# A change to a kernel

A Trainium2 kernel in raw Bass. Each change is traced through the code before it is run; then its result is given, and at the end why.

## The inputs

From the reference program:

~~~python
D_MODEL = 1024
BATCH = 1
SEQ = 256
DEPTH = 2
CHUNK = 64
N_A = DEPTH // 2
N_B = DEPTH - N_A
N_DENSE = (DEPTH + 1) // 2
N_MOE = DEPTH // 2
GMLP_CHUNK = 128
A_FFN = 6 * D_MODEL
A_HALF = A_FFN // 2
A_GROUPS = 8
A_GROUP_DIM = A_HALF // A_GROUPS
B_HEAD_DIM = 64
B_HEADS = D_MODEL // B_HEAD_DIM
Q_BLOCK = 128
D_FF = ((8 * D_MODEL // 3 + 255) // 256) * 256
N_EXPERTS = 8
TOP_K = 2
D_EXPERT = 7 * D_MODEL // 2
RMS_EPS = 1e-6
NEG_INF = -1e30
HEAD_DIM = 64
ROT_DIM = HEAD_DIM // 4
ROPE_THETA = 500000.0
DIL_GROUPS = ((128, 1), (512, 4), (2048, 16))
HEADS_PER_DIL_GROUP = 2
N_HEADS_A = len(DIL_GROUPS) * HEADS_PER_DIL_GROUP
N_HEADS_B = 6
N_HEADS_M = 4
MOBA_BLOCK = 256
MOBA_TOPK = 3
MOBA_Q_CHUNK = 32
N_MEM = 256
D_FF_2 = 4 * D_MODEL
N_BRANCH = 3
WIDTH_A = N_HEADS_A * HEAD_DIM
WIDTH_A_OUT = HEADS_PER_DIL_GROUP * HEAD_DIM
WIDTH_B = N_HEADS_B * HEAD_DIM
WIDTH_M = N_HEADS_M * HEAD_DIM
D_IN = 3 * WIDTH_A + 3 * WIDTH_B + WIDTH_M + N_BRANCH * D_MODEL
def setup_inputs(seed=0):
    out = dict(first_inputs(seed))
    for name, value in second_inputs(seed + 1).items():
        if name != "x":
            out[name + "_2"] = value
    return out
def setup_inputs(seed=0):
    import zlib
    import numpy as np
    out = dict(_drawn_inputs(seed))
    spreads = {}
    factors = {'a_v_norm_g': 3.173,
     'kv_norm_g': 8.0,
     'kv_b_f': 3.658,
     'k_norm_g': 3.925,
     'b_norm_g': 4.478,
     'q_norm_g': 8.0,
     'norm_mix_2': 3.945,
     'norm_mem_2': 8.0}
    for name, (base, spread) in spreads.items():
        noise = np.random.default_rng([zlib.crc32(name.encode()), seed]).standard_normal(out[name].shape)
        drawn = base * np.exp(spread * noise) if base else spread * noise
        out[name] = jnp.asarray(drawn.astype(out[name].dtype))
    for name, factor in factors.items():
        out[name] = (out[name] * factor).astype(out[name].dtype)
    return out
~~~

## The kernel

This version passes the check below. Parts that the changes do not touch are left out, as marked.

~~~python
# ... lines 1 to 3 stand in the diff
F32 = mybir.dt.float32
F32R = mybir.dt.float32r
BF16 = mybir.dt.bfloat16
I32 = mybir.dt.int32
U32 = mybir.dt.uint32
ALU = mybir.AluOpType
ACT = mybir.ActivationFunctionType
AX = mybir.AxisListType
P = 128
S = 256
NT = S // P
D = 1024
KC = D // P
BANK = 512
EPS = 1e-6
DEPTH = 2
HD = 64
# ... lines 21 to 23 left out
NA = A_HALF // BANK
D_FF = 2816
NF = D_FF // 256
HEADS = D // HD
N_EXP = 8
D_EXP = 3584
NS = D_EXP // BANK
SLOTS = P
# ... lines 32 to 45 left out
N_MASK = 6
# ... lines 47 to 50 left out
G_K, G_Q, G_BF, G_L = 48, 49, 50, 51
N_SML = G_L + DEPTH * 3 * KC
GATES = [0, 1, 4, 5, 2, 3]
QKVG = [("kv", 0), ("kv", 1), ("bi", 0), ("bi", 1), ("kv", 2), ("kv", 3), ("bi", 2), ("bi", 3)]
def unit_numbers():
    first, layer = [], []
    two = lambda *k: [(*k, 0), (*k, 1)]
# ... lines 58 to 99 left out
T_NUM, T_BANK, T_PREV = {}, {}, {}
def number_fills():
    last = [None, None]
    for where, keys in (("first", T_FIRST), ("layer", T_LAYER)):
# ... lines 104 to 114 left out
H_NUM = {k: n for n, k in enumerate(H_FIRST + H_LAYER)}
N_HL = len(H_LAYER)
PROJ = {k: n for n, k in enumerate([("av", c) for c in range(NA)] + QKVG + [("in", c) for c in range(NQ)] + [("mk", 0)]
                                   + [("in", NQ + c) for c in GATES])}
N_PL = NQ + NG + 1
HID = {k: n for n, k in enumerate([("au", c) for c in range(NA)] + [("fu", c) for c in range(NF)]
                                  + [("mu", c) for c in range(NU)])}
NORMS = {k: n for n, k in enumerate(["A", "V", "F", "KV", "K", "Q", "M", "X", "Mem", "U"])}
LATE = {k: n for n, k in enumerate(["A", "F", "KV", "M", "X", "Mem", "U"])}
XRS = {k: n for n, k in enumerate(["O0", "O", "M", "Y0", "Y"])}
H_STAGE = {k: n for n, k in enumerate(["A", "F", "B", "X", "U"])}
def expert_units():
    keys = [("up", 0, j) for j in range(4)]
    for s in range(1, NS):
        keys += [("up", s, j) for j in range(4)] + [("dn", s - 1, i) for i in range(2)]
    return keys + [("dn", NS - 1, i) for i in range(2)]
EXPERT = expert_units()
N_EU = len(EXPERT)
EU = {k: n for n, k in enumerate(EXPERT)}
assert N_EU % RING == 0 and N_EU % E_RAW == 0
E_SCAT = 4
CAUSAL, NEAR, D4, D4OFF, D16, D16OFF = range(N_MASK)
def items_first():
    out = []
    for t in range(NT):
        n = 8 // (t + 1)
        for h0 in range(0, HEADS, n):
            out.append((t, [(h, [(h, h // 2, kt, ("v", h), CAUSAL if kt == t else None, h) for kt in range(t + 1)])
                            for h in range(h0, h0 + n)]))
    return out
def items_layer():
    out = []
    for t in range(NT):
        a = []
        for hh in range(H_A):
            tiles = []
            for g, (diag, off) in enumerate(((CAUSAL, NEAR), (D4, D4OFF), (D16, D16OFF))):
                head = 2 * g + hh
                tiles += [(head, head // 2, kt, ("a", head), diag if kt == t else off, None) for kt in range(t + 1)]
            a.append((hh, tiles))
        b = [(H_A + H_M + h, [(6 + h, 3 + h // 2, kt, ("b", h), CAUSAL if kt == t else None, None) for kt in range(t + 1)])
             for h in range(H_B)]
        m = [(H_A + h, [(12 + h, 6 + h // 2, kt, ("m", h), None, None) for kt in range(NT)])
             for h in range(H_M)]
        if t == 0:
            out += [(t, a), (t, b)]
        else:
            out += [(t, a[0:1]), (t, a[1:2]), (t, b[0:3]), (t, b[3:6])]
        out.append((t, m))
    return out
ITEMS1, ITEMS2 = items_first(), items_layer()
BESIDE1 = [[0], [1], [2], [3], [4, 6], [5], [7]]
AHEAD1 = [("bi", 2, 0), ("bi", 2, 0), ("bi", 2, 1), ("bi", 2, 1), ("bi", 3, 0), None, None]
BESIDE2 = [[6, 7], [8, 9], [10, 11], [12, 13], [14, 15], [16, 17], [18, 19], [20], [21]]
N_I1, N_I2 = len(ITEMS1), len(ITEMS2)
def program(nc, x, mem, cst_d, masks_d, sml_d, gv_d, gm_d, gfin_d, a_w_spatial, kv_f, m_w_router, w_first, w_expert,
            w_layer, out):
    ctx = ExitStack()
    with ctx:
        def sb(name, shape, dt=F32):
            return ctx.enter_context(nc.sbuf_tensor(name, shape, dt))
        def sem(name):
            return ctx.enter_context(nc.semaphore(name))
        raw = sb("raw", [P, RING, UNIT])
        w_hi = sb("w_hi", [P, RING, UNIT], F32R)
        w_lo = sb("w_lo", [P, RING, UNIT], F32R)
        h = sb("h", [P, NT, D])
        xr = sb("xr", [P, NT, D])
        x_hi = sb("x_hi", [P, KC, S], F32R)
        x_lo = sb("x_lo", [P, KC, S], F32R)
        t_hi = sb("t_hi", [P, KC, S], F32R)
        t_lo = sb("t_lo", [P, KC, S], F32R)
# ... lines 187 to 193 stand in the diff
        identb = sb("identb", [P, P], BF16)
        maskb = sb("maskb", [P, N_MASK, P], BF16)
        wf = sb("wf", [P, KC, HEADS])
        wr = sb("wr", [P, KC, N_EXP])
        wr2 = sb("wr2", [P, KC, 2 * N_EXP], F32R)
        ss = sb("ss", [P, NT])
        var = sb("var", [P, 2 * HEADS])
        sd = sb("sd", [P, 2 * HEADS])
        rs = sb("rs", [P, 2 * HEADS])
        rsn = sb("rsn", [P, len(LATE), NT])
        ssv = sb("ssv", [P, NT, NA])
        nmx = sb("nmx", [P, 2, 8])
        sums = sb("sums", [P, NT, HEADS])
        rsum = sb("rsum", [P, NT, HEADS])
        npass_i = sb("npass_i", [P, 1], I32)
# ... lines 209 to 213 left out
        ones2 = cst[:, C_ONES:C_ONES + S]
# ... lines 215 to 227 left out
        sel = slab(5).rearrange("p (h j) -> p h j", h=HEADS)
# ... lines 229 to 231 left out
        ncum = sq_t[:, 1, 0:S]
# ... lines 233 to 251 left out
        km = qkv[:, :, NQ * BANK:NQ * BANK + 2 * W_M]
# ... lines 253 to 256 left out
        Y = ctx.enter_context(nc.psum_tensor("Y", [P, 4, BANK], F32))
        U = ctx.enter_context(nc.psum_tensor("U", [P, 2, BANK], F32))
        T = ctx.enter_context(nc.psum_tensor("T", [P, 2, BANK], F32))
        logit_bank = Y[:, 0:2, :].rearrange("p a n -> p (a n)")
        o_bank = T[:, :, :].rearrange("p a n -> p (a n)")
        p_sb = gu[:, :, :].rearrange("p a n -> p (a n)")
        pT_sb = pr[:, :, :].rearrange("p a n -> p (a n)")
        def pair(n):
            return [U[:, t, :] for t in range(NT)] if n % 2 == 0 else [Y[:, t, :] for t in range(NT)]
        side = [Y[:, NT + t, :] for t in range(NT)]
        def branch_banks(br):
            return {0: [Y[:, 0, :], Y[:, 1, :]], 2: [U[:, 0, :], U[:, 1, :]], 1: [Y[:, 2, :], Y[:, 3, :]]}[br]
        def hid_banks(key):
            return pair(1 if key[1] == 1 else 0)
        def gate_unit(b):
            return ("in", NQ + GATES[b // 2]), b % 2
        s_const = sem("s_const")
        s_x = sem("s_x")
        s_mask = sem("s_mask")
        s_wsp = sem("s_wsp")
        s_gv = sem("s_gv")
        s_wf = sem("s_wf")
        s_wr = sem("s_wr")
# ... lines 280 to 286 stand in the diff
        lo_ready = sem("lo_ready")
        unit_used = sem("unit_used")
        t_filled = sem("t_filled")
        t_split = sem("t_split")
        t_done = sem("t_done")
        n_var = sem("n_var")
# ... lines 293 to 309 left out
        mx_ready = sem("mx_ready")
        p_ready = sem("p_ready")
        p_turned = sem("p_turned")
        pT_a = sem("pT_a")
        pT_v = sem("pT_v")
# ... lines 315 to 402 left out
        def _(sp):
            sp.dma_start(h[:, :, :], x.rearrange("b (t p) d -> p (b t) d", p=P)).then_inc(s_x, 16)
            sp.dma_start(cst[:, :], cst_d).then_inc(s_const, 16)
            sp.dma_start(sml[:, :], sml_d).then_inc(s_const, 16)
# ... lines 407 to 411 left out
            sp.sem_inc(e_lo, E_RAW)
# ... lines 413 to 426 left out
            for l in range(DEPTH):
                for u in range(N_FIRST, N_FIRST + N_LAYER):
                    if u == N_FIRST + RING:
                        sp.wait_ge(h_done, h_no("X", 1, l))
# ... lines 431 to 435 left out
                sp.dma_start(out[0, t * P:(t + 1) * P, :], xr[:, t, :]).then_inc(s_out, 16)
            sp.wait_ge(s_out, NT * 16)
        @block.gpsimd
        def _(pool):
            pool.dma_start(mask_f, masks_d).then_inc(s_mask, 16)
            pool.dma_start(ws, a_w_spatial[0].rearrange("g i j -> i g j")).then_inc(s_wsp, 16)
# ... lines 442 to 448 stand in the diff
            pool.dma_start(gfin, gfin_d.partition_broadcast(P)).then_inc(s_gfin, 16)
        @block.scalar
        def _(act):
            at = [0]
            def hi(u, l=None):
                s = unit_slot(u)
                n = LANDED[u]
                act.wait_ge(loaded[s], n if l is None else l * (N_LAYER // RING * 16) + n)
                if u >= RING:
                    n = u + 1 - RING
                    act.wait_ge(unit_used, n if l is None else l * N_LAYER + n)
                act.activation(w_hi[:, s, :], raw[:, s, :], ACT.Copy).then_inc(hi_ready, 1)
            def ahead(key, l=None):
                end = N_FIRST if l is None else N_FIRST + N_LAYER
# ... lines 463 to 470 left out
            def split_rows(name, dest, gain, l=None, groups=4, start=0):
                for g in range(start, groups):
                    act.wait_ge(t_filled, filled((name, g), l))
                    b = T_BANK[name, g]
                    t, k0, tok = token_tile(g)
                    if gain is None:
                        last = act.activation(dest[:, k0:k0 + 4, tok], T[:, b, :].rearrange("p (k n) -> p k n", k=4), ACT.Copy)
# ... lines 478 to 505 left out
            def mlp(name, dname, n_chunks, chunks, per, func, norm, l=None, beside=None):
                width = BANK if chunks == 4 else 256
                hidden((name, 0), func, norm, l, width)
                if beside is not None:
# ... lines 510 to 519 left out
            def split_hidden(key, chunks, l=None):
                buf = key[1] % 2
                for b in range(chunks // 2):
# ... lines 523 to 525 left out
                    act.activation(d.rearrange("p k n -> p (k n)"), T[:, T_BANK[k], :], ACT.Copy).then_inc(t_split, 1)
            def split_o0(dest, chunks, l=None):
                act.wait_ge(o0_turned, 1 if l is None else l + 2)
                for g in range(2):
                    k = slice(4 * g, min(4 * g + 4, chunks))
                    n = k.stop - k.start
                    act.activation(dest[:, k, 0:P], Y[:, g, 0:n * P].rearrange("p (k n) -> p k n", k=n),
                                   ACT.Copy).then_inc(o0_hi, 1)
            def softmax(items, beside, l=None):
                beside(-1)
                for i in range(-1, len(items)):
                    if i >= 0:
                        beside(i)
                        pT_copy(i, l)
                    if i + 1 == len(items):
                        split_o0(*((x_hi, KC) if l is None else (t_hi, 6)), l)
                    if i + 1 == len(items):
                        break
                    t, outs = items[i + 1]
                    act.wait_ge(mx_ready, item_no(i + 1, l))
                    at_col = 0
                    for j, (o, tiles) in enumerate(outs):
                        w = len(tiles) * P
                        last = act.activation(p_sb[:, at_col:at_col + w], logit_bank[:, at_col:at_col + w], ACT.Exp,
                                              bias=nmx[:, (i + 1) % 2, j:j + 1], accum_out=sums[:, t, o:o + 1])
                        at_col += w
                    last.then_inc(p_ready, 1)
            def pT_copy(i, l):
                act.wait_ge(p_turned, item_no(i, l))
                act.activation(pT_sb[:, 0:BANK], U[:, 0, :], ACT.Copy).then_inc(pT_a, 1)
            act.wait_ge(s_const, 32)
            split_rows("nA", x_hi, gains(G_A), groups=2)
            hi(0)
            at[0] = 1
            split_rows("nA", x_hi, gains(G_A), start=2)
            ahead(("av", 0, 0))
            root("A", NT)
            for c in range(NA):
                evac(("av", c), lambda t: v_a[:, t, c * BANK:(c + 1) * BANK], ACT.Gelu, pair(c), "A")
            root("V", NT)
            def spatial():
                for j in range(1, NT * A_GROUPS, 2):
                    t, g = j // A_GROUPS, j % A_GROUPS
                    act.wait_ge(t_filled, filled(("sp", j)))
                    act.activation(v_a[:, t, g * A_GD:(g + 1) * A_GD], T[:, T_BANK["sp", j], 0:A_GD], ACT.Identity,
                                   bias=sml[:, G_BT + g:G_BT + g + 1]).then_inc(sp_a, 1)
# ... lines 572 to 577 left out
            def evac_part(key, banks):
                name, c = key
                dest = {"kv": (k_t, v_t), "bi": (q_t, gate_t)}[name][c // 2]
                evac(key, lambda t: dest[:, t, c % 2 * BANK:(c % 2 + 1) * BANK],
                     ACT.Sigmoid if name == "bi" and c >= 2 else ACT.Copy, banks, "KV")
            evac_part(QKVG[0], pair(0))
# ... lines 584 to 595 left out
            act.activation(fe[0:HEADS, :], fa[0:HEADS, :], ACT.Exp).then_inc(f_e, 1)
            evac_part(("kv", 2), side)
            act.wait_ge(f_z, 2)
            act.activation(fe[0:HEADS, :], fa[0:HEADS, :], ACT.Ln).then_inc(f_e, 1)
# ... lines 600 to 611 left out
            act.activation(gate_t[:, 1, BANK:2 * BANK], side[1], ACT.Sigmoid, scale=late("KV", 1)).then_inc(proj_out, 1)
# ... lines 613 to 616 left out
            act.activation(gw[:, :, 1:2], gw[:, :, 0:1], ACT.Exp).then_inc(r_exp, 1)
            act.wait_ge(unit_used, N_FIRST)
            act.sem_inc(e_used, RING)
            def gather_hi(b, n):
                act.wait_ge(e_gath, n)
                act.activation(x_hi[:, 4 * b:4 * b + 4, 0:SLOTS], Y[:, 3 - b, :].rearrange("p (k n) -> p k n", k=4),
                               ACT.Copy).then_inc(e_ghi, 1)
# ... lines 624 to 628 left out
            with act.Fori(0, npass) as ps:
                g0 = act.snap(ps * (2 * (N_EXP + 1)))
                with act.Fori(0, N_EXP) as e:
# ... lines 632 to 637 left out
                    def e_hi_next():
# ... lines 639 to 642 left out
                        act.activation(w_hi[:, s, :], e_raw(k), ACT.Copy).then_inc(e_hi, 1)
# ... lines 644 to 653 left out
                    for s in range(NS):
# ... lines 655 to 658 left out
                        act.activation(gu[:, 0, :], U[:, 0, :], ACT.Silu).then_inc(e_silu, 1)
# ... lines 660 to 662 left out
                        act.activation(t_hi[:, 4 * (s % 2):4 * (s % 2) + 4, 0:SLOTS],
                                       T[:, s % 2, :].rearrange("p (k n) -> p k n", k=4), ACT.Copy).then_inc(e_thi, 1)
# ... lines 665 to 670 left out
            for l in range(DEPTH):
# ... lines 672 to 705 left out
                act.activation(t_hi[:, 0:4, P:S], T[:, 0, :].rearrange("p (k n) -> p k n", k=4), ACT.Copy).then_inc(t_split, 1)
                act.wait_ge(t_filled, filled(("oT2", 3), l))
                act.activation(t_hi[:, 4:6, P:S], T[:, 1, 0:S].rearrange("p (k n) -> p k n", k=2), ACT.Copy).then_inc(t_split, 1)
# ... lines 709 to 717 left out
            for t in range(NT):
                act.wait_ge(n_var, norm_no("X") + DEPTH * 3 + t)
                act.activation(sd[:, t:t + 1], var[:, t:t + 1], ACT.Sqrt).then_inc(n_sd, 1)
        @block.vector
        def _(dve):
# ... lines 723 to 728 left out
            def lo(u, l=None):
                s = unit_slot(u)
                dve.wait_ge(hi_ready, u + 1 if l is None else l * N_LAYER + (u + 1))
# ... lines 732 to 737 left out
            def row_scale(src, key, l=None):
# ... lines 739 to 742 left out
                dve.tensor_scalar(var[:, 0:NT], ss[:, 0:NT], 1.0 / D, EPS, ALU.mult, ALU.add).then_inc(n_var, 1)
# ... lines 744 to 757 left out
            def split_rows(name, hi_d, lo_d, gain, l=None, groups=4, start=0):
                for g in range(start, groups):
                    dve.wait_ge(t_split, split((name, g), l))
                    b = T_BANK[name, g]
                    t, k0, tok = token_tile(g)
# ... lines 763 to 770 left out
                    last.then_inc(t_done, 1)
# ... lines 772 to 805 left out
            def split_hidden(key, chunks, l=None):
                buf = key[1] % 2
                for b in range(chunks // 2):
                    k = (*key, b) if chunks == 4 else key
                    dve.wait_ge(t_split, split(k, l))
                    sl = slice(4 * buf + 2 * b, 4 * buf + 2 * b + 2)
                    dve.tensor_tensor(t_lo[:, sl, :].rearrange("p k n -> p (k n)"), T[:, T_BANK[k], :],
                                      t_hi[:, sl, :].rearrange("p k n -> p (k n)").bitcast(F32),
                                      ALU.subtract).then_inc(t_done, 1)
# ... lines 815 to 824 left out
            def add_tile(t):
                for n in range(2):
                    hs = h[:, t, n * BANK:(n + 1) * BANK]
                    last = dve.tensor_tensor(hs, hs, Y[:, 2 * t + n, :], ALU.add)
                return last
            def after_h(stage, l=None):
                dve.wait_ge(h_done, h_no(stage, NT - 1, l))
            def softmax(items, beside, finish, l=None):
                for i in range(-1, len(items)):
                    if i >= 0:
                        n = sum(len(o[1]) for o in items[i][1]) * P
                        dve.wait_ge(p_turned, item_no(i, l))
                        dve.tensor_copy(pT_sb[:, BANK:n], U[:, 1, 0:n - BANK]).then_inc(pT_v, 1)
                    if i + 1 < len(items):
                        outs = items[i + 1][1]
                        w = len(outs[0][1]) * P
                        dve.wait_ge(l_filled, item_no(i + 1, l))
                        dve.tensor_reduce(nmx[:, (i + 1) % 2, 0:len(outs)],
                                          logit_bank[:, 0:len(outs) * w].rearrange("p (o w) -> p o w", w=w),
                                          AX.X, ALU.max, negate=True).then_inc(mx_ready, 1)
                    beside(i)
                    if i + 1 == len(items):
                        split_o0(*((x_hi, x_lo, KC) if l is None else (t_hi, t_lo, 6)), l)
                    if i >= 0 and (i + 1 == len(items) or items[i + 1][0] != items[i][0]):
                        dve.wait_ge(pv_done, item_no(i, l))
                        finish(items[i][0])
            def over_sums(t, n):
                order(dve.reciprocal(rsum[:, t, 0:n], sums[:, t, 0:n]))
                return dve.tensor_tensor(xr[:, t, 0:n * HD].rearrange("p (o d) -> p o d", d=HD),
                                         o_bank[:, 0:n * HD].rearrange("p (o d) -> p o d", d=HD),
                                         rsum[:, t, 0:n].unsqueeze(2).to_broadcast([P, n, HD]), ALU.mult)
# ... lines 856 to 864 left out
            dve.tensor_copy(identb[:, :], ident).then_inc(s_bf, 1)
            dve.tensor_copy(maskb[:, :, :].rearrange("p m n -> p (m n)"), mask_f).then_inc(s_bf, 1)
            dve.wait_ge(s_bf, 2)
            for c in range(NA):
                ahead(("av", c, 1))
                if c == 1:
                    for i in range(2):
                        dve.wait_ge(t_filled, filled(("wsT", i)))
                        dve.tensor_copy(wsT[:, 4 * i:4 * i + 4, :].rearrange("p g n -> p (g n)"),
                                        T[:, T_BANK["wsT", i], :]).then_inc(t_done, 1)
                    dve.wait_ge(t_done, filled(("wsT", 1)))
# ... lines 876 to 888 left out
            dve.tensor_scalar(var[:, 0:NT], ss[:, :], 1.0 / A_HALF, EPS, ALU.mult, ALU.add).then_inc(n_var, 1)
            inverse(NT, "V")
            for t in range(NT):
                dve.tensor_scalar(wsr[:, t, :, :].rearrange("p g i -> p (g i)"), wsT[:, :, :].rearrange("p g i -> p (g i)"),
                                  rs[:, t:t + 1], None, ALU.mult).then_inc(v_ready, 1)
            ahead(("au", 0, 1))
            for j in range(0, NT * A_GROUPS, 2):
                t, g = j // A_GROUPS, j % A_GROUPS
                dve.wait_ge(t_filled, filled(("sp", j)))
                dve.tensor_scalar(v_a[:, t, g * A_GD:(g + 1) * A_GD], T[:, T_BANK["sp", j], 0:A_GD],
                                  sml[:, G_BT + g:G_BT + g + 1], None, ALU.add).then_inc(sp_v, 1)
            dve.wait_ge(sp_v, A_GROUPS * NT // 2)
            dve.wait_ge(sp_a, A_GROUPS * NT // 2)
            dve.sem_inc(t_done, NT * A_GROUPS)
# ... lines 903 to 920 left out
            def head_norm(rows, key, after):
# ... lines 922 to 926 left out
                dve.tensor_scalar(var[:, :], var[:, :], 1.0 / HD, EPS, ALU.mult, ALU.add).then_inc(n_var, 1)
                ahead(after)
                inverse(2 * HEADS, key)
                for t in range(NT):
                    r3 = rows[:, t, :].rearrange("p (o d) -> p o d", d=HD)
                    last = dve.tensor_tensor(r3, r3, rs[:, t * HEADS:(t + 1) * HEADS].unsqueeze(2).to_broadcast([P, HEADS, HD]),
                                             ALU.mult)
# ... lines 934 to 946 left out
            order(dve.tensor_copy(fe[0:HEADS, :], T[0:HEADS, 0, S:2 * S]))
            dve.tensor_tensor(fz[0:HEADS, :], T[0:HEADS, 0, 0:S], fe[0:HEADS, :], ALU.mult).then_inc(t_done, 1)
            dve.wait_ge(t_done, filled(("fT", 0)))
            order(dve.tensor_scalar(fz[0:HEADS, :], fz[0:HEADS, :], sml[0:HEADS, G_BF:G_BF + 1], None, ALU.add))
            order(dve.tensor_scalar(fe[0:HEADS, :], fz[0:HEADS, :], -1.0, None, ALU.mult))
            dve.tensor_tensor(fa[0:HEADS, :], fe[0:HEADS, :], fz[0:HEADS, :], ALU.min).then_inc(f_z, 1)
            ahead(("kv", 2, 1))
            dve.wait_ge(f_e, 1)
            dve.tensor_scalar(fa[0:HEADS, :], fe[0:HEADS, :], 1.0, None, ALU.add).then_inc(f_z, 1)
            for g in range(4):
                dve.wait_ge(t_filled, filled(("kT", g)))
                dve.tensor_scalar(kT[:, 2 * g:2 * g + 2, :].rearrange("p k n -> p (k n)"), T[:, T_BANK["kT", g], :],
                                  sml[:, G_K:G_K + 1], None, ALU.mult).then_inc(t_done, 1)
            dve.wait_ge(f_e, 2)
# ... lines 961 to 975 stand in the diff
            def finish1(t):
                over_sums(t, HEADS).then_inc(o_done, 1)
            def beside1(i):
                if AHEAD1[i + 1]:
                    ahead(AHEAD1[i + 1])
                if i == N_I1 - 2:
# ... lines 982 to 996 left out
            for t in range(NT):
                last = dve.scalar_tensor_tensor(xr[:, t, :], h[:, t, :], late("M", t), gm_b, ALU.mult, ALU.mult)
            last.then_inc(xr_ready, 1)
            dve.wait_ge(r_logits, 1)
            order(dve.tensor_copy(lg, U[:, :, N_EXP:2 * N_EXP]))
            order(dve.tensor_tensor(lg, U[:, :, 0:N_EXP], lg, ALU.add))
# ... lines 1003 to 1054 left out
            with dve.Fori(0, npass) as ps:
                dispatch(0)
                with dve.Fori(0, N_EXP) as e:
# ... lines 1058 to 1075 left out
                    for s in range(NS):
                        e_ahead(EU["up", s, 3])
                        dve.wait_ge(e_silu, step0 + (s + 1))
                        dve.tensor_tensor(pr[:, 0, :], gu[:, 0, :], U[:, 1, :], ALU.mult).then_inc(e_hid, 1)
# ... lines 1080 to 1088 left out
                        if s == 2:
                            dve.wait_ge(e_turn, n + 1)
                            dve.tensor_copy(comb, Y[:, 2, 0:S]).then_inc(e_comb, 1)
# ... lines 1092 to 1095 left out
            for l in range(DEPTH):
# ... lines 1097 to 1115 left out
                row_scale(h, "X", l)
# ... lines 1117 to 1124 left out
                for t in range(NT):
                    heads = qkv[:, t, 0:6 * W_A].rearrange("p (g z) -> p g z", g=2)[:, :, 0:2 * W_A]\
                        .rearrange("p g (h d) -> p g h d", d=HD)
                    x1, x2 = heads[:, :, :, 0:ROT], heads[:, :, :, ROT:2 * ROT]
                    shape = [P, 2, 12, ROT]
                    cs = cst[:, C_COS + t * ROT:C_COS + (t + 1) * ROT].unsqueeze(1).unsqueeze(1).to_broadcast(shape)
                    sn = cst[:, C_SIN + t * ROT:C_SIN + (t + 1) * ROT].unsqueeze(1).unsqueeze(1).to_broadcast(shape)
                    for f, (a, b) in enumerate(((x1, cs), (x2, sn), (x2, cs), (x1, sn))):
                        last = dve.tensor_tensor(rot[:, f], a, b, ALU.mult)
# ... lines 1134 to 1136 left out
                    if t == 0:
                        order(last)
                last.then_inc(v_ready, 1)
                def ahead_gate(b):
                    key, hf = gate_unit(b)
                    ahead((*key, hf), l)
# ... lines 1143 to 1154 stand in the diff
                    dve.tensor_copy(kT[:, 2 * g:2 * g + 2, :].rearrange("p k n -> p (k n)"),
                                    T[:, T_BANK["kT2", g], :]).then_inc(t_done, 1)
                ahead_gate(2)
                def finish2(t):
                    over_sums(t, H_A + H_B + H_M).then_inc(o_done, 1)
                softmax(ITEMS2, lambda i: ahead_gate(min(4 + i, 10)), finish2, l)
                for g, n in ((2, 4), (3, 2)):
                    dve.wait_ge(t_split, split(("oT2", g), l))
                    k = slice(4 * (g - 2), 4 * (g - 2) + n)
                    dve.tensor_tensor(t_lo[:, k, P:S], T[:, g % 2, 0:n * P].rearrange("p (k n) -> p k n", k=n),
                                      t_hi[:, k, P:S].bitcast(F32), ALU.subtract).then_inc(t_done, 1)
                def gate_branch(br, t, src):
                    for n in range(2):
                        gs = gat[:, t, br * D + n * BANK:br * D + (n + 1) * BANK]
                        last = dve.tensor_tensor(gs, gs, src(t, n), ALU.mult)
# ... lines 1170 to 1203 left out
            for t in range(NT):
# ... lines 1205 to 1207 left out
                dve.wait_ge(h_done, h_no("X", t, DEPTH))
# ... lines 1209 to 1211 left out
                dve.tensor_scalar(var[:, one], ss[:, one], 1.0 / D, EPS, ALU.mult, ALU.add).then_inc(n_var, 1)
                dve.wait_ge(n_sd, norm_no("X") + DEPTH * 3 + t)
# ... lines 1214 to 1216 left out
                dve.scalar_tensor_tensor(xr[:, t, :], h[:, t, :], rs[:, one], gfin, ALU.mult, ALU.mult).then_inc(xr_ready, 1)
        @block.tensor
        def _(pe):
# ... lines 1220 to 1228 left out
            def up_moved(key, banks, name, rows, ready, l=None):
                for t, hf in ((0, 0), (0, 1), (1, 0), (1, 1)):
# ... lines 1231 to 1234 left out
                    pe.wait_ge(t_done, filled((name, 2 * t + hf), l))
# ... lines 1236 to 1243 left out
            def up_tile(key, hf, t, banks, a_hi, a_lo):
                s = unit_slot(UNITS[(*key, hf)])
                for q in range(4):
                    kc = 4 * hf + q
                    w = slice(q * BANK, (q + 1) * BANK)
                    tok = slice(t * P, (t + 1) * P)
# ... lines 1250 to 1269 left out
            def down_tile(key, t, a_hi, a_lo, first, final):
                s = unit_slot(UNITS[key])
                tok = slice(t * P, (t + 1) * P)
# ... lines 1273 to 1295 left out
            def out_moved(key, turned, rows, ready, between, l=None, beside_first=False):
                part = lambda i: (x_hi[:, 2 * i:2 * i + 2, :], x_lo[:, 2 * i:2 * i + 2, :])
                for t, i in ((0, 0), (0, 1), (1, 0), (1, 1)):
# ... lines 1299 to 1303 left out
                    if t == 1 or not beside_first:
                        pe.wait_ge(t_done, filled((turned, 2 * t), l))
# ... lines 1306 to 1308 left out
                pe.wait_ge(t_done, filled((turned, 3), l))
                down_last_two([(key, 2), (key, 3)], [part(2), part(3)], between, l)
            def fill(key, l=None):
                prev = T_PREV[key]
                if prev is not None:
                    pe.wait_ge(t_done, filled(prev, l))
                return T[:, T_BANK[key], :]
            def turn_rows(name, rows, l=None, groups=4, start=0):
                for g in range(start, groups):
                    bank = fill((name, g), l)
                    t, k0, tok = token_tile(g)
# ... lines 1320 to 1337 left out
            def mlp(name, dname, n_chunks, chunks, per, between, l=None, moved=None):
                def downs(c, units):
                    last_fill = (name, c, chunks // 2 - 1) if chunks == 4 else (name, c)
                    pe.wait_ge(t_done, filled(last_fill, l))
# ... lines 1342 to 1364 left out
                pe.wait_ge(t_done, filled((name, c, 1) if chunks == 4 else (name, c), l))
# ... lines 1366 to 1368 left out
            def spatial():
                for j in range(NT * A_GROUPS):
# ... lines 1371 to 1374 left out
                    else:
                        pe.wait_ge((sp_v, sp_a)[j % 2], j // 2)
                        bank = T[:, T_BANK["sp", j], :]
                    pe.matmul(bank[:, 0:A_GD], wsr[:, t, g, :], v_a[:, t, g * A_GD:(g + 1) * A_GD], start=True, stop=True)\
                        .then_inc(t_filled, 1)
            def turn_o0(chunks, l=None):
                pe.wait_ge(*((xr_ready, xr_no("O0")) if l is None else (o_done, o_no(0, l))))
                for c in range(chunks):
                    last = pe.transpose(Y[:, c // 4, c % 4 * P:(c % 4 + 1) * P], xr[:, 0, c * P:(c + 1) * P], ident)
                last.then_inc(o0_turned, 1)
            def softmax(items, value, beside, l=None):
# ... lines 1386 to 1403 stand in the diff
                for i in range(len(items)):
                    t, outs = items[i]
                    pe.wait_ge(p_ready, item_no(i, l))
                    n = sum(len(tiles) for _, tiles in outs)
                    for j in range(n):
                        last = pe.transpose(U[:, j // 4, j % 4 * P:(j % 4 + 1) * P], p_sb[:, j * P:(j + 1) * P], ident)
                    last.then_inc(p_turned, 1)
                    if i + 1 < len(items):
                        logits(i + 1)
                    else:
                        turn_o0(KC if l is None else 6, l)
                    beside(i)
                    pe.wait_ge(pT_a, item_no(i, l))
                    pe.wait_ge(pT_v, item_no(i, l))
                    if i >= 1 and items[i - 1][0] != t:
                        pe.wait_ge(o_done, o_no(t - 1, l))
                    j = 0
                    for o, tiles in outs:
                        for m, tile in enumerate(tiles):
                            last = pe.matmul(o_bank[:, o * HD:(o + 1) * HD], pT_sb[:, j * P:(j + 1) * P], value(tile),
                                             start=m == 0, stop=m == len(tiles) - 1)
# ... lines 1425 to 1429 left out
            pe.wait_ge(t_done, filled(("nA", 3)))
# ... lines 1431 to 1442 left out
            for n in range(4):
                if n == 0:
                    up_moved(QKVG[0], pair(0), "nKV", h, h_tile("F"))
                else:
                    if n == 2:
                        pe.wait_ge(t_done, filled(("nB", 3)))
# ... lines 1449 to 1482 left out
            pe.wait_ge(t_done, filled(("qT", 3)))
# ... lines 1484 to 1495 left out
            for t in range(NT):
# ... lines 1497 to 1499 left out
                pe.wait_ge(t_done, filled(("nM", 2 * t + 1)))
# ... lines 1501 to 1510 left out
            pe.matmul(U[:, 0, 32:32 + N_EXP], ones, chosen[:, 1, :], start=False, stop=True).then_inc(r_place, 1)
# ... lines 1512 to 1525 left out
            with pe.Fori(0, npass) as ps:
# ... lines 1527 to 1529 left out
                with pe.Fori(0, N_EXP) as e:
# ... lines 1531 to 1535 left out
                    tok = slice(0, SLOTS)
# ... lines 1537 to 1599 left out
            for l in range(DEPTH):
# ... lines 1601 to 1610 left out
                pe.wait_ge(t_done, filled(("nMem", 3), l))
# ... lines 1612 to 1636 left out
                pe.wait_ge(t_done, filled(("kT2", 3), l))
                def value(tile):
                    which, head = tile[3]
# ... lines 1640 to 1651 left out
                y_rows = lambda t, l=l: pe.wait_ge(xr_ready, xr_no(("Y0", "Y")[t], l))
                def branch_part(kc, t):
# ... lines 1654 to 1656 left out
                    tok = slice(t * P, (t + 1) * P)
# ... lines 1658 to 1675 left out
                pe.wait_ge(t_done, filled(("oT2", 3), l))
# ... lines 1677 to 1730 left out
def kernel(**inputs):
# ... lines 1732 to 1736 left out
    sml = np.zeros((P, N_SML), f32)
    for at, name in ((G_A, "a_norm_g"), (G_F, "f_norm_g"), (G_KV, "kv_norm_g"), (G_B, "b_norm_g"), (G_M, "m_norm_g")):
        sml[:, at:at + KC] = a[name].reshape(KC, P).T
    sml[:, G_BT:G_BT + A_GROUPS] = a["a_b_spatial"][0].T
    sml[:, G_K] = np.tile(a["k_norm_g"], 2)
    sml[:, G_Q] = np.tile(a["q_norm_g"][0], 2)
# ... lines 1743 to 1755 left out
    for name, v in arrays.items():
        feeds[f"in_{name}"] = v
        args.append(nc.dram_tensor(f"in_{name}", v.shape, mybir.dt.from_np(v.dtype), kind="ExternalInput").ap())
# ... lines 1759 to 1761 left out
~~~

## The check

Each version is built for the chip and then run in the instruction-level simulator with its race detector on. The run must end, and the outputs must be finite and agree with the reference within bounds. A version can fail by a data race, a semaphore race, a deadlock, NaN or inf, wrong values, a read of memory that it has not written, or a refusal by the build. The simulator fills memory that was never written with NaN and refuses most reads of bytes that still belong to an earlier tile.

## Change 1, to the kernel above

~~~diff
--- before.py
+++ after.py
@@ -1,3 +1,4 @@
+import itertools
 from contextlib import ExitStack
 import concourse.bass as bass
 from concourse import mybir
@@ -187,7 +188,7 @@
         gu = sb("gu", [P, NT, BANK])
         pr = sb("pr", [P, NT, BANK])
         arena = sb("arena", [P, 6 * NT * D])
-        qz = sb("qz", [P, HEADS, S])
+        qT = sb("qT", [P, KC, S])
         kT = sb("kT", [P, KC, S])
         cst = sb("cst", [P, N_CST])
         sml = sb("sml", [P, N_SML])
@@ -280,7 +281,6 @@
         s_gm = sem("s_gm")
         s_mem = sem("s_mem")
         s_gfin = sem("s_gfin")
-        s_zero = sem("s_zero")
         s_bf = sem("s_bf")
         loaded = [sem(f"loaded{i}") for i in range(RING)]
         hi_ready = sem("hi_ready")
@@ -442,7 +442,6 @@
             pool.dma_start(gv_b, gv_d.partition_broadcast(P)).then_inc(s_gv, 16)
             pool.dma_start(wf[:, :, :], kv_f.rearrange("(kc p) n -> p kc n", p=P)).then_inc(s_wf, 16)
             pool.dma_start(wr[:, :, :], m_w_router[0].rearrange("(kc p) n -> p kc n", p=P)).then_inc(s_wr, 16)
-            pool.memset(qz[:, :, :], 0.0).then_inc(s_zero, 1)
             pool.wait_ge(xr_ready, xr_no("O"))
             pool.dma_start(gm_b, gm_d.partition_broadcast(P)).then_inc(s_gm, 16)
             pool.wait_ge(o_done, o_no(1, DEPTH - 1))
@@ -961,15 +960,10 @@
             order(dve.scalar_tensor_tensor(fa[0:HEADS, :], fz[0:HEADS, :], 0.0, fe[0:HEADS, :], ALU.min, ALU.subtract))
             dve.tensor_tensor_scan(ncum[0:HEADS, :], ones2[0:HEADS, :], fa[0:HEADS, :], 0.0, ALU.mult, ALU.subtract).then_inc(ncum_ready, 1)
             ahead(("kv", 3, 0))
-            dve.wait_ge(s_zero, 1)
             for g in range(4):
                 dve.wait_ge(t_filled, filled(("qT", g)))
-                for half in range(2):
-                    r = slice(half * HD, (half + 1) * HD)
-                    last = dve.tensor_scalar(qz[r, 4 * g + half:4 * g + 4:2, :],
-                                             T[r, T_BANK["qT", g], :].rearrange("p (k n) -> p k n", k=2),
-                                             sml[r, G_Q:G_Q + 1], HD ** -0.5, ALU.mult, ALU.mult)
-                last.then_inc(t_done, 1)
+                dve.tensor_scalar(qT[:, 2 * g:2 * g + 2, :].rearrange("p k n -> p (k n)"), T[:, T_BANK["qT", g], :],
+                                  sml[:, G_Q:G_Q + 1], HD ** -0.5, ALU.mult, ALU.mult).then_inc(t_done, 1)
             ahead(("kv", 3, 1))
             def output_gate(t):
                 dve.tensor_tensor(xr[:, t, :], xr[:, t, :], gate_t[:, t, :], ALU.mult).then_inc(xr_ready, 1)
@@ -1143,12 +1137,8 @@
                 ahead_gate(0)
                 for g in range(4):
                     dve.wait_ge(t_filled, filled(("qT2", g), l))
-                    for half in range(2):
-                        r = slice(half * HD, (half + 1) * HD)
-                        last = dve.tensor_scalar(qz[r, 4 * g + half:4 * g + 4:2, :],
-                                                 T[r, T_BANK["qT2", g], :].rearrange("p (k n) -> p k n", k=2),
-                                                 HD ** -0.5, None, ALU.mult)
-                    last.then_inc(t_done, 1)
+                    dve.tensor_scalar(qT[:, 2 * g:2 * g + 2, :].rearrange("p k n -> p (k n)"), T[:, T_BANK["qT2", g], :],
+                                      HD ** -0.5, None, ALU.mult).then_inc(t_done, 1)
                 ahead_gate(1)
                 for g in range(4):
                     dve.wait_ge(t_filled, filled(("kT2", g), l))
@@ -1386,18 +1376,21 @@
                 def logits(i):
                     if i >= 1:
                         pe.wait_ge(p_ready, item_no(i - 1, l))
-                    c = 0
-                    for o, tiles in items[i][1]:
-                        for head, kp, kt, v, mask, forget in tiles:
-                            dst = logit_bank[:, c:c + P]
-                            q = qz[:, head, items[i][0] * P:(items[i][0] + 1) * P]
-                            keys = slice(kt * P, (kt + 1) * P)
-                            last = pe.matmul(dst, q, kT[:, kp, keys], start=True, stop=forget is None and mask is None)
-                            if forget is not None:
-                                last = pe.matmul(dst, sel[:, forget, :], ncum[:, keys], start=False, stop=mask is None)
-                            if mask is not None:
-                                last = pe.matmul(dst, identb[:, :], maskb[:, mask, :], start=False, stop=True)
-                            c += P
+                    tok = slice(items[i][0] * P, (items[i][0] + 1) * P)
+                    tiles = [tile for _, tiles in items[i][1] for tile in tiles]
+                    even = [(n, tile) for n, tile in enumerate(tiles) if tile[0] % 2 == 0]
+                    odd = [(n, tile) for n, tile in enumerate(tiles) if tile[0] % 2 == 1]
+                    mixed = [pair for two in itertools.zip_longest(even, odd) for pair in two if pair is not None]
+                    for n, (head, kp, kt, v, mask, forget) in mixed:
+                        r = slice(head % 2 * HD, (head % 2 + 1) * HD)
+                        last = pe.matmul(logit_bank[:, n * P:(n + 1) * P], qT[r, kp, tok], kT[r, kp, kt * P:(kt + 1) * P],
+                                         start=True, stop=forget is None and mask is None)
+                    for n, (head, kp, kt, v, mask, forget) in enumerate(tiles):
+                        dst = logit_bank[:, n * P:(n + 1) * P]
+                        if forget is not None:
+                            last = pe.matmul(dst, sel[:, forget, :], ncum[:, kt * P:(kt + 1) * P], start=False, stop=mask is None)
+                        if mask is not None:
+                            last = pe.matmul(dst, identb[:, :], maskb[:, mask, :], start=False, stop=True)
                     last.then_inc(l_filled, 1)
                 logits(0)
                 beside(-1)
~~~

### Trace

1. Hunks, in order.
   - Import of `itertools`, for host-side Python only.
   - SBUF `qz` [P, 16, 256] becomes `qT` [P, 8, 256].
   - Semaphore `s_zero` is removed.
   - The pool memset of `qz`, with its `s_zero` increment, is removed.
   - First-program q copy: the wait on `s_zero` and two half-partition `tensor_scalar` instructions per g become one full-partition instruction into `qT[:, 2g:2g+2, :]`, with one `t_done` increment.
   - Layer q copy: the same change, on the `qT2` fills.
   - PE `logits`: the per-tile chain of q·k, forget and mask becomes two loops, first all q·k matmuls (K=64, even and odd heads interleaved), then all forget and mask matmuls. It writes `logit_bank`, which is Y banks 0 and 1, and increments `l_filled` once.

2. Space. `qz` took 16·256·4 = 16384 bytes per partition and `qT` takes 8·256·4 = 8192. The total falls by 8 KiB.

3. Removed semaphore. `s_zero` loses its declaration, its one visible increment and its one visible wait together. The memset existed to supply the zero half of each head's 128 rows. Does anything still need those zeros? The new operands are `qT[r, kp, tok]` and `kT[r, kp, ...]` with `r` of 64 partitions, so no zero rows are read. Any use in the omitted lines cannot be seen.

4. Is all of `qT` written before it is read? For g = 0, 1, 2, 3 the DVE writes k slices 0:2, 2:4, 4:6 and 6:8, each over 128 partitions and 256 tokens, which is the whole tile. Before, head `4*g + half` and the next at step 2 took rows of half `half`, so head h corresponds to slice h//2 and half h%2. The new read uses `kp` and `head % 2`. In ITEMS1, kp = h//2. In ITEMS2, a-heads use head//2, b-heads 6+h use 3+h//2, and m-heads 12+h use 6+h//2. All equal head//2 and parity agrees, so the addressing is right.

5. Legality of the new copy. `T[:, T_BANK["qT", g], :]` is one PSUM tensor of 512 elements per partition, and the output flattens 2·256 = 512. The scalar `sml[:, G_Q:G_Q+1]` is a [P, 1] SBUF pointer holding `np.tile(q_norm_g[0], 2)`, so both halves see the right gain. In the layer version the scalar is an immediate. Output is fp32 in SBUF.

6. Counts. `t_done` received one increment per g from `last`; it still receives one per g, four in total. `pe.wait_ge(t_done, filled(("qT", 3)))` keeps its value. In the layers, the printed PE wait is on `("kT2", 3)`, whose DVE copies come after the `qT2` copies on the strict-FIFO DVE queue, each a counted increment of the same semaphore. The reads of `qT` are covered.

7. Could the next layer's copy overwrite `qT` while logits still read it? The copy waits on `t_filled` for `("qT2", g)`, a PE fill issued after the previous layer's logits. The Trainium skill's TensorE page states that matmuls complete in program order, so that fill's increment comes after the old reads.

8. Now `logits`. Take ITEMS1 item 0: t = 0, n = 8, heads 0 to 7, one tile each, every tile with mask CAUSAL and `forget` = h. `even` is n = 0, 2, 4, 6 and `odd` is n = 1, 3, 5, 7, so `mixed` is 0, 1, 2, 3, 4, 5, 6, 7. Columns are n·128: tiles 0 to 3 fill Y bank 0 and tiles 4 to 7 fill Y bank 1.

9. Operands of the q·k matmuls: stationary `qT[r, kp, tok]` is [64, 128], moving `kT[r, kp, ...]` is [64, 128], both starting at partition 0 or both at 64. Those are legal row positions, and K=64 gives the full dot product over HD.

10. Does the regrouping keep the accumulation? Each q·k matmul has `start=True` and, here, `stop=False`. Per the Trainium skill's PSUM page, a matmul with the first flag clears the written bits of the whole 2 KiB bank over the quadrants it writes, not just its own columns; a later matmul without the flag overwrites where the bit is clear. Each output covers 128 partitions, hence all four quadrants. Run bank 0:
   - tile 0 start: bits set on columns 0:128.
   - tile 1 start: bank bits cleared, then set on 128:256.
   - tile 2 start: cleared, then set on 256:384.
   - tile 3 start: cleared, then set on 384:512 only.
   Data of tiles 0 to 2 remain, with their bits clear.

11. Second loop, n = 0: `matmul(dst, sel[:, forget, :], ncum[...], start=False, ...)` meets clear bits, so it replaces the q·k scores with the forget term and sets the bits. The mask matmul then adds. Tile 0 ends as forget plus mask, with q·k gone. Tiles 1 and 2 go the same way. Tile 3 alone has its bits set and keeps the full sum. In bank 1, tiles 4 to 6 lose q·k and tile 7 keeps it. Six heads of eight are wrong in the first item.

12. Middle case, t = 1: four heads, two tiles each. `even` is n = 0, 1, 4, 5, `odd` is 2, 3, 6, 7, and `mixed` is 0, 2, 1, 3, 4, 6, 5, 7. The last starts are tile 3 in bank 0 and tile 7 in bank 1. All tiles have `forget`, so tiles 0, 1, 2 and 4, 5, 6 lose q·k. A head such as h0 (n = 0, 1) loses both its tiles.

13. Layer items. m items have neither mask nor forget, so nothing follows the start matmuls and their data survive the bit clearing. a and b tiles with masks lose q·k wherever the tile was not the last start in its bank. The old order finished each tile's chain before the next start, so clearing was harmless there.

14. Does this stay finite? Forget terms plus mask values are reduced by max and exponentiated with that bias, as before. The values are finite; attention weights simply ignore the scores for most tiles.

15. A second danger: consecutive q·k matmuls, for example tiles 0 and 1, use row positions 0 and 64 and write the same bank and quadrants with no wait between them. The PSUM page warns that different row tiles must not access one bank at the same time: on the chip this raises a collision or corrupts sums. Whether the simulator's detector reports two TensorE instructions on one queue is not something the skill says; with matmuls completing in queue order it may treat them as ordered.

16. `last` is the final matmul of whichever loop ran last, so `l_filled` is incremented once per item and completes last. No deadlock follows.

17. Ranking. The loss of q·k in step 11 is certain on every schedule, from the first attention item. The row-tile bank conflict of step 15 is real for hardware but depends on the detector. Finite wrong outputs are the forecast, with a reported bank conflict as the main alternative.

Verdict before the run: it gives wrong values (chance of passing: 3 in 100).

### Result

The version failed with a data race.

~~~text
PsumBankConflict: PSUM bank conflict (core 0): PE WRITE(Y) and the earlier PE WRITE(Y) both use PSUM bank 0, partitions 0-31, and nothing orders them: the earlier instruction is PE instruction #2175 and engine PE is only synchronized with PE instructions through #2150. PSUM collision: two Tensor Engine matmuls from different row tiles (stationary operands at SBUF partitions 0 and 64, tiling mode 64x128) write the same PSUM bank quadrant (partitions 0-127 and 0-127) without ordering. The PE array runs different row tiles of one tiling mode concurrently; on trn2 this is NRT error 1004 (PSUM_COLLISION) at 4 or more fp32 columns per matmul and silently wrong sums at 1-2 columns.
Prior Instruction I-7037 :  PE Matmult wait:S[s_bf]>=2 out=[dt.float32@Y_set:[[2048, 128], [1, 128]]] in=[dt.float32@kT_set:[[2048, 64], [1, 128]], dt.float32@qT_set:[[2048, 64], [1, 128]]] start_tensor_calc=True stop_tensor_calc=False tile_size=(64, 128) tile_position=(0, 0) 
Current Instruction I-7038 :  PE Matmult out=[dt.float32@Y_set+128:[[2048, 128], [1, 128]]] in=[dt.float32@kT_set+131072:[[2048, 64], [1, 128]], dt.float32@qT_set+131072:[[2048, 64], [1, 128]]] start_tensor_calc=True stop_tensor_calc=False tile_size=(64, 128) tile_position=(64, 0) 
Prior Instruction Traceback:
  File 
~~~

## Trying a fix

Step 15 found it: #7037 and #7038 are tiles 0 and 1, row tiles 0 and 64, both in Y bank 0, with PE ordered only through #2150. Separate banks or a wait between parities would cure the conflict. Steps 10 to 13 name a second, hidden loss of q·k.

~~~diff
--- before.py
+++ after.py
@@ -282,4 +282,5 @@
         s_mem = sem("s_mem")
         s_gfin = sem("s_gfin")
+        l_half = sem("l_half")
         s_bf = sem("s_bf")
         loaded = [sem(f"loaded{i}") for i in range(RING)]
@@ -1379,17 +1380,25 @@
                     tok = slice(items[i][0] * P, (items[i][0] + 1) * P)
                     tiles = [tile for _, tiles in items[i][1] for tile in tiles]
-                    even = [(n, tile) for n, tile in enumerate(tiles) if tile[0] % 2 == 0]
-                    odd = [(n, tile) for n, tile in enumerate(tiles) if tile[0] % 2 == 1]
-                    mixed = [pair for two in itertools.zip_longest(even, odd) for pair in two if pair is not None]
-                    for n, (head, kp, kt, v, mask, forget) in mixed:
-                        r = slice(head % 2 * HD, (head % 2 + 1) * HD)
-                        last = pe.matmul(logit_bank[:, n * P:(n + 1) * P], qT[r, kp, tok], kT[r, kp, kt * P:(kt + 1) * P],
-                                         start=True, stop=forget is None and mask is None)
-                    for n, (head, kp, kt, v, mask, forget) in enumerate(tiles):
-                        dst = logit_bank[:, n * P:(n + 1) * P]
-                        if forget is not None:
-                            last = pe.matmul(dst, sel[:, forget, :], ncum[:, kt * P:(kt + 1) * P], start=False, stop=mask is None)
-                        if mask is not None:
-                            last = pe.matmul(dst, identb[:, :], maskb[:, mask, :], start=False, stop=True)
+                    for half in range(2):
+                        if half == 1:
+                            pe.wait_ge(l_half, item_no(i, l))
+                        even = [(n, tile) for n, tile in enumerate(tiles) if tile[0] % 2 == 0 and n // 4 == half]
+                        odd = [(n, tile) for n, tile in enumerate(tiles) if tile[0] % 2 == 1 and n // 4 == 1 - half]
+                        for both in itertools.zip_longest(even, odd):
+                            group = [entry for entry in both if entry is not None]
+                            for n, (head, kp, kt, v, mask, forget) in group:
+                                r = slice(head % 2 * HD, (head % 2 + 1) * HD)
+                                last = pe.matmul(logit_bank[:, n * P:(n + 1) * P], qT[r, kp, tok],
+                                                 kT[r, kp, kt * P:(kt + 1) * P],
+                                                 start=True, stop=forget is None and mask is None)
+                            for n, (head, kp, kt, v, mask, forget) in group:
+                                dst = logit_bank[:, n * P:(n + 1) * P]
+                                if forget is not None:
+                                    last = pe.matmul(dst, sel[:, forget, :], ncum[:, kt * P:(kt + 1) * P],
+                                                     start=False, stop=mask is None)
+                                if mask is not None:
+                                    last = pe.matmul(dst, identb[:, :], maskb[:, mask, :], start=False, stop=True)
+                        if half == 0:
+                            last.then_inc(l_half, 1)
                     last.then_inc(l_filled, 1)
                 logits(0)
~~~

In each half of an item, even heads write one Y bank and odd heads the other; the wait on `l_half` precedes the swap. Each tile's chain ends before the next start in its bank, so q·k survives. `l_half` replaces the removed `s_zero` in the semaphore total and rises once per item, because every item has tiles in both halves. The main remaining risk is how the detector treats full-row matmuls beside the 64-row tiles in one bank. Chance of passing: 85 in 100.

The patched version passed the check.

The run confirms the bank split, the `l_half` wait and the per-pair chains only together; the patched version was not run on a chip. It cures the fault. It gives up issuing all q·k matmuls first, and the wait orders nothing needed in single-parity items such as `a[0:1]`. In the cause, "#7037" and "#7038" should read I-7037 and I-7038. "every item has tiles in both halves" rests on left-out `H_A`, `H_B` and `H_M`.

## Why change 1 failed

The deciding rule stands on the Trainium skill's PSUM page: different row tiles may not access one PSUM bank at the same time, and software must order them. Before the change `q = qz[:, head, ...]` covered 128 partitions, half of them zero, so each matmul spanned all rows of the array and queue order was enough.

A chip would be harmed: the page measured error 1004 at four or more fp32 columns per matmul, and these have 128.

The trace in hindsight. Step 15 found the pair and the chip's rule, but doubted that the detector reports it: "with matmuls completing in queue order it may treat them as ordered". Completion order does not keep such writes apart. The PSUM page states that two TensorE writes from different row tiles of one tiling mode into one bank and quadrant raise the collision, and the TensorE page has such tiles running concurrently.

Step 17 then ranked wrongly. The conflict needs no particular schedule either, and is met at the second matmul of the first loop, before any forget matmul of step 11 is issued.

The has_written fault of steps 10 to 13 follows from the code and the PSUM page, but its effect was not run, since the check stopped earlier. The patched version does not have it: each pair's forget and mask matmuls come before the next pair's starts, and the two tiles of a pair sit in different banks.

To carry over. When matmul operands cover only some of the array's rows, list each matmul's start partition, tiling mode, output bank and output quadrants: two matmuls from different row tiles of one tiling mode must not write the same bank and quadrant unless a wait or an explicit drain orders them, and one TensorE queue is not such an order.
